# A change to a kernel

A Trainium2 kernel in Tile. Each change is traced through the code before it is run; then its result is given, and at the end why.

## The inputs

From the reference program:

~~~python
D_MODEL = 1024
BATCH = 1
SEQ = 256
DEPTH = 1
DEC_BATCH = 8
DEC_SEQ = 4
PAST_LEN = 1024
PAGE_SIZE = 128
D_PLE = 256
A_GROUPS = 4
A_WIDTH = 128
A_CHUNK = 128
A_DIM = A_GROUPS * A_WIDTH
B_HEADS = 8
B_HEAD_DIM = 64
B_DIM = B_HEADS * B_HEAD_DIM
MOBA_BLOCK = 256
MOBA_TOPK = 3
Q_BLOCK = 64
D_FF = 4 * D_MODEL
IN_DIM = 2 * A_DIM + 3 * B_DIM
EPS = 1e-6
kernel_name = "hymba_gmlp_moba_decode_step"
_drawn_inputs = setup_inputs
def setup_inputs(seed: int = 0) -> dict:
    key = jax.random.key(seed)
    ks = jax.random.split(key, 24)
    n_pages = PAST_LEN // PAGE_SIZE
    n_used = DEC_BATCH * n_pages
    n_pool = n_used + (n_used + 3) // 4
    f32 = jnp.float32
    nrm = lambda k, shp, sc: jax.random.normal(k, shp, f32) * sc
    gain = lambda k, shp: 1.0 + 0.05 * jax.random.normal(k, shp, f32)
    page_table = jax.random.permutation(ks[6], n_pool)[:n_used].reshape(DEC_BATCH, n_pages).astype(jnp.int32)
    return {
        "x_prompt": nrm(ks[0], (BATCH, SEQ, D_MODEL), 1.0),
        "x_sample": nrm(ks[1], (DEC_BATCH, DEC_SEQ, D_MODEL), 1.0),
        "p_prompt": nrm(ks[2], (DEPTH, BATCH, SEQ, D_PLE), 1.0),
        "p_sample": nrm(ks[3], (DEPTH, DEC_BATCH, DEC_SEQ, D_PLE), 1.0),
        "cache_k": nrm(ks[4], (DEPTH, n_pool, PAGE_SIZE, B_HEADS, B_HEAD_DIM), 1.0),
        "cache_v": nrm(ks[5], (DEPTH, n_pool, PAGE_SIZE, B_HEADS, B_HEAD_DIM), 1.0),
        "page_table": page_table,
        "ln1": gain(ks[7], (DEPTH, D_MODEL)),
        "w_in": nrm(ks[8], (DEPTH, D_MODEL, IN_DIM), D_MODEL ** -0.5),
        "a_v_norm": gain(ks[9], (DEPTH, A_GROUPS, A_WIDTH)),
        "a_ws": nrm(ks[10], (DEPTH, A_GROUPS, A_CHUNK, A_CHUNK), A_CHUNK ** -0.5),
        "a_bs": gain(ks[11], (DEPTH, A_GROUPS, A_CHUNK)),
        "q_norm": gain(ks[12], (DEPTH, B_HEAD_DIM)),
        "k_norm": gain(ks[13], (DEPTH, B_HEAD_DIM)),
        "w_out": nrm(ks[14], (DEPTH, A_DIM + B_DIM, D_MODEL), (A_DIM + B_DIM) ** -0.5),
        "ln2": gain(ks[15], (DEPTH, D_MODEL)),
        "w_up": nrm(ks[16], (DEPTH, D_MODEL, D_FF), D_MODEL ** -0.5),
        "w_down": nrm(ks[17], (DEPTH, D_FF, D_MODEL), D_FF ** -0.5),
        "ln3": gain(ks[18], (DEPTH, D_MODEL)),
        "w_ple_gate": nrm(ks[19], (DEPTH, D_MODEL, D_MODEL), D_MODEL ** -0.5),
        "w_ple_proj": nrm(ks[20], (DEPTH, D_PLE, D_MODEL), D_PLE ** -0.5),
        "ple_norm": gain(ks[21], (DEPTH, D_MODEL)),
    }
def setup_inputs(seed=0):
    import zlib
    import numpy as np
    out = dict(_drawn_inputs(seed))
    spreads = {}
    factors = {'a_bs': 2.705, 'q_norm': 8.0, 'ln3': 8.0, 'ple_norm': 3.587}
    for name, (base, spread) in spreads.items():
        noise = np.random.default_rng([zlib.crc32(name.encode()), seed]).standard_normal(out[name].shape)
        drawn = base * np.exp(spread * noise) if base else spread * noise
        out[name] = __import__('jax').numpy.asarray(drawn.astype(out[name].dtype))
    for name, factor in factors.items():
        out[name] = (out[name] * factor).astype(out[name].dtype)
    return out
~~~

## The kernel

This version passes the check below.

~~~python
from contextlib import ExitStack
import concourse.bass as bass
import concourse.tile as tile
from concourse import mybir
from concourse._compat import with_exitstack
F32 = mybir.dt.float32
F32R = mybir.dt.float32r
I32 = mybir.dt.int32
AF = mybir.ActivationFunctionType
OP = mybir.AluOpType
AX = mybir.AxisListType
N = 288
NP = 256
NS = 32
D = 1024
EPS = 1e-6
SCALE = 0.125
NEG = -1e30
NRAW = 4
NHI = 3
NKV = 4
NTMP = 10
LEAD = 8.0
N_IN = 20
NPOOL = 80
POOL_PAGES = (1, 4, 7)
ORDER = (
    "q q m q q k k k K k v v K v v a K a a a K u u u V u G G V G G V "
    "A - V A - K K A - K A - K o V o V V V o o O O O O"
).split()
@with_exitstack
def tile_decode_step(ctx: ExitStack, tc: tile.TileContext, w, xT, pT, kT, vP, pt, vec, const, aws, abd, abs_,
                     y_o, k_o, v_o, s_o):
    nc = tc.nc
    ctx.enter_context(tc.manual_schedule())
    pe, act, dve, pool, sp = nc.tensor, nc.scalar, nc.vector, nc.gpsimd, nc.sync
    sb = ctx.enter_context(tc.tile_pool(name="sb", bufs=1))
    ps = ctx.enter_context(tc.tile_pool(name="ps", bufs=1, space=bass.MemoryType.PSUM))
    uid = [0]
    def stile(shape, tag, bufs=1, dt=F32):
        uid[0] += 1
        return sb.tile(shape, dt, name=f"{tag}_{uid[0]}", tag=tag, bufs=bufs)
    def ptile(tag, bufs):
        uid[0] += 1
        return ps.tile([128, 512], F32, name=f"{tag}_{uid[0]}", tag=tag, bufs=bufs)
    def mm_ps():
        return ptile("mm", 3)
    def misc_ps():
        return ptile("misc", 3)
    def s_ps():
        return ptile("S", 2)
    def tmp():
        return stile([128, N], "tmp", NTMP)
    pt_sb = stile([1, 64], "pt", dt=I32)
    vec_sb = stile([128, 38], "vec")
    cst = stile([128, 476], "const")
    aws_sb = stile([128, 4, 128], "aws")
    abd_sb = stile([NS, 4, NS], "abd")
    abs_sb = stile([128, 4, 128], "abs")
    ones = stile([128, 128], "ones")
    eps = stile([128, 1], "eps")
    pool.dma_start(pt_sb, pt)
    pool.dma_start(vec_sb, vec)
    dve.memset(ones, 1.0)
    dve.memset(eps, EPS)
    heps = stile([128, 1], "heps")
    dve.memset(heps, -0.5 * EPS)
    ln1 = lambda k: vec_sb[:, k:k + 1]
    ln2 = lambda k: vec_sb[:, 8 + k:9 + k]
    ln3 = lambda k: vec_sb[:, 16 + k:17 + k]
    plen = lambda k: vec_sb[:, 24 + k:25 + k]
    avn = lambda k: vec_sb[:, 32 + k:33 + k]
    qng = vec_sb[:, 36:37]
    kng = vec_sb[:, 37:38]
    ident = cst[:, 0:128]
    cmask = cst[:, 128:256]
    blk = cst[:, 256:384]
    omask = cst[:, 384:448]
    hmask = cst[:, 448:456]
    sel = cst[:, 456:472]
    iota = cst[:, 472:476]
    h = stile([128, 8, N], "h")
    e = stile([128, 8, N], "e")
    T1 = stile([128, 4 * N], "T1")
    Qbd = stile([128, 4 * N], "T6")
    pool.memset(Qbd, 0.0)
    Qb = Qbd[:, :1024].rearrange("p (j b q h) -> p j b q h", j=4, b=8, q=4, h=8)
    NW = w.shape[0]
    raw, hi, lo = {}, {}, {}
    def load_w(c, parts=1):
        if c >= NW:
            return
        raw[c] = stile([128, 1024], "raw", NRAW)
        n = 1024 // parts
        for i in range(parts):
            sp.dma_start(raw[c][:, n * i:n * i + n], w[c][:, n * i:n * i + n])
    def split_hi(c, a=0, b=1024):
        if c >= NW:
            return
        if a == 0:
            hi[c] = stile([128, 1024], "hi", NHI, F32R)
        act.activation(hi[c][:, a:b], raw[c][:, a:b], AF.Copy)
    def split_lo(c, a=0, b=1024):
        if c >= NW:
            return
        if a == 0:
            lo[c] = stile([128, 1024], "lo", NHI, F32R)
        dve.tensor_tensor(lo[c][:, a:b], raw[c][:, a:b], hi[c][:, a:b].bitcast(F32), OP.subtract)
    kvt = {}
    pace = {"pe": 0.0, "dma": 0.0, "page": 0, "used": 0}
    def load_pages(us, tile_needed=-1):
        pace["pe"] += us
        while pace["page"] < 128:
            t, i = divmod(pace["page"], 8)
            if t >= pace["used"] + NKV or (t > tile_needed and pace["dma"] >= pace["pe"] + LEAD):
                return
            if i == 0:
                kvt[t] = stile([128, 4096], "kv", NKV)
            g, kind, n = t // 8, (t // 4) % 2, t % 4
            b4, j = i // 2, i % 2
            eng = pool if i in POOL_PAGES else sp
            idx = (4 * g + b4) * 8 + 2 * n + j
            page = eng.value_load(pt_sb[0:1, idx:idx + 1], min_val=0, max_val=NPOOL - 1)
            src = (vP if kind else kT)[bass.ds(page, 1)].rearrange("o p f -> p (o f)")
            eng.dma_start(kvt[t][:, 512 * i:512 * (i + 1)], src)
            pace["page"] += 1
            pace["dma"] += 0.73
    pending = []
    def resume(gen):
        r = next(gen, None)
        if r is not None:
            pending.append([r, gen])
    def due(n):
        while True:
            q = next((q for q in pending if q[0] == n), None)
            if q is None:
                return
            pending.remove(q)
            resume(q[1])
    def step(unit=None, weights=None, us=2.95):
        if weights is not None:
            split_hi(weights + 2)
        for q in pending:
            q[0] = q[0] - 1 if q[0] else 0
            if q[0] == 0:
                q[0] = -1
        due(-1)
        if unit is not None:
            resume(unit)
        if weights is not None:
            split_lo(weights + 2)
            load_w(weights + 2 + NRAW)
            pace["dma"] += 1.46
        load_pages(us)
        due(0)
    def drain():
        while pending:
            step()
    def mm3(out, wh, wl, xh, xl, start, stop):
        pe.matmul(out, lhsT=wh, rhs=xh, start=start, stop=False)
        pe.matmul(out, lhsT=wh, rhs=xl, start=False, stop=False)
        pe.matmul(out, lhsT=wl, rhs=xh, start=False, stop=stop)
    def split(dh, dl, src, scale=None):
        if scale is None:
            act.activation(dh, src, AF.Copy)
            dve.tensor_tensor(dl, src, dh.bitcast(F32), OP.subtract)
        else:
            act.activation(dh, src, AF.Copy, scale=scale)
            dve.scalar_tensor_tensor(dl, src, scale, dh.bitcast(F32), OP.mult, OP.subtract)
    def stat(src, lhsT):
        p = misc_ps()
        pe.matmul(p[:, :N], lhsT=lhsT, rhs=src, start=True, stop=True)
        return p[:, :N]
    def rsqrt_act(ss, count):
        y, v, y2 = tmp(), tmp(), tmp()
        act.activation(y, ss, AF.Abs_reciprocal_sqrt, bias=eps, scale=1.0 / count)
        act.activation(v, ss, AF.Identity, bias=heps, scale=-0.5 / count)
        act.activation(y2, y, AF.Square)
        return y, v, y2
    def rsqrt_dve(r, y, v, y2):
        dve.tensor_tensor(v, v, y2, OP.mult)
        dve.scalar_tensor_tensor(r, v, 1.5, y, OP.add, OP.mult)
    def g_rstd(name, acc):
        t = rsqrt_act(stat(acc, ones), D)
        yield 0
        st[name] = stile([128, N], "rs", 2)
        rsqrt_dve(st[name], *t)
    st = {}
    def k8(c, A, B, p=None):
        p = mm_ps() if p is None else p
        for k in range(8):
            s = slice(128 * k, 128 * k + 128)
            mm3(p[:, :N], hi[c][:, s], lo[c][:, s], A[:, k], B[:, k], k == 0, k == 7)
        return p[:, :N]
    p_sb = stile([128, 2, N], "T5")
    sp.dma_start(p_sb, pT)
    load_w(0, 2)
    sp.dma_start(h[:, 0:4], xT[:, 0:4])
    load_w(1)
    sp.dma_start(h[:, 4:8], xT[:, 4:8])
    load_w(2, 2)
    load_w(3)
    pool.dma_start(cst, const)
    ph = T1[:, :2 * N].bitcast(F32R).rearrange("p (k n) -> p k n", k=2)
    pl = T1[:, 2 * N:].bitcast(F32R).rearrange("p (k n) -> p k n", k=2)
    split(ph, pl, p_sb)
    for i in range(2):
        split_hi(0, 512 * i, 512 * i + 512)
        split_lo(0, 512 * i, 512 * i + 512)
    load_w(4)
    Ah = stile([128, 8, N], "Ah", dt=F32R)
    Al = stile([128, 8, N], "Al", dt=F32R)
    sqx = [stile([128, 4, N], "T2"), stile([128, 4, N], "T3")]
    xacc = [tmp(), tmp()]
    def x_split(i):
        for k in range(4 * i, 4 * i + 4):
            split(Ah[:, k], Al[:, k], h[:, k], ln1(k))
    ep = []
    def u_p(c):
        for j in range(4):
            p = [mm_ps, mm_ps, s_ps, misc_ps][j]()
            ep.append(p)
            for k in range(2):
                s = slice(512 * k + 128 * j, 512 * k + 128 * j + 128)
                mm3(p[:, :N], hi[c][:, s], lo[c][:, s], ph[:, k], pl[:, k], k == 0, k == 1)
    def e_copy(a, b):
        for m in range(a, b):
            act.activation(e[:, m], ep[m][:, :N], AF.Copy)
    u_p(0)
    x_split(0)
    split_hi(1)
    split_lo(1)
    load_w(5)
    e_copy(0, 1)
    u_p(1)
    x_split(1)
    for i in range(2):
        split_hi(2, 512 * i, 512 * i + 512)
        split_lo(2, 512 * i, 512 * i + 512)
    load_w(6)
    e_copy(1, 4)
    split_hi(3)
    split_lo(3)
    load_w(7)
    e_copy(4, 8)
    def g_x():
        for i in range(2):
            act.activation(sqx[i], h[:, 4 * i:4 * i + 4], AF.Square)
        yield 0
        for i in range(2):
            dve.tensor_reduce(xacc[i], sqx[i].rearrange("p k n -> p n k"), AX.X, OP.add)
        dve.tensor_tensor(xacc[0], xacc[0], xacc[1], OP.add)
        yield 2
        yield from g_rstd("r1", xacc[0])
    resume(g_x())
    def g_embed():
        acc = stile([128, N], "eacc")
        act.activation(acc, e[:, 0], AF.Square)
        for m in range(1, 8):
            yield 1
            q = tmp()
            act.activation(q, e[:, m], AF.Square)
            dve.tensor_tensor(acc, acc, q, OP.add)
        yield 1
        t = rsqrt_act(stat(acc, ones), D)
        yield 0
        r = stile([128, N], "rs", 2)
        rsqrt_dve(r, *t)
        for m in range(8):
            yield 1
            dve.scalar_tensor_tensor(e[:, m], e[:, m], plen(m), r, OP.mult, OP.mult)
    def in_tile(c, name, tag):
        j = (c - 2) % 4
        if j == 0:
            st[name] = stile([128, 4, N], tag)
        return j, st[name][:, j]
    def u_qk(c, name, tag, g):
        p = k8(c, Ah, Al, s_ps() if c == 3 else None)
        yield {2: 3, 3: 2}.get(c, 1)
        j, dst = in_tile(c, name, tag)
        dve.tensor_tensor(dst, p, st["r1"], OP.mult)
        sq = tmp()
        act.activation(sq, dst, AF.Square)
        yield 2 if c in (4, 5) else 1
        t = rsqrt_act(stat(sq, blk), 64)
        yield 0
        r = tmp()
        rsqrt_dve(r, *t)
        dve.scalar_tensor_tensor(dst, dst, g, r, OP.mult, OP.mult)
        if name == "q":
            for hh in range(2):
                pp = slice(64 * hh, 64 * hh + 64)
                src = dst[pp, NP:N].rearrange("p (b q) -> p b q", b=8)
                if hh:
                    act.activation(Qb[pp, j, :, :, 2 * j + hh], src, AF.Copy)
                else:
                    dve.tensor_copy(Qb[pp, j, :, :, 2 * j + hh], src)
        elif j == 3:
            yield 2
            act.dma_start(k_o, st["k"])
    def nat(src, dst_p, dst_s):
        p = misc_ps()
        for c in range(2):
            pe.transpose(p[:, 128 * c:128 * c + 128], src[:, 128 * c:128 * c + 128], ident)
        pe.transpose(p[0:NS, 256:384], src[:, NP:N], ident)
        act.activation(dst_p, p[:, 0:256].rearrange("p (c f) -> p c f", c=2), AF.Copy)
        act.activation(dst_s, p[0:NS, 256:384], AF.Copy)
    vn_p = stile([128, 2, 512], "vnp")
    vn_s = stile([NS, 512], "vns")
    def u_v(c):
        p = k8(c, Ah, Al)
        yield 1
        j, dst = in_tile(c, "v", "T4")
        dve.tensor_tensor(dst, p, st["r1"], OP.mult)
        yield 1
        f = slice(128 * j, 128 * j + 128)
        nat(dst, vn_p[:, :, f], vn_s[:, f])
        if j == 3:
            act.dma_start(v_o, st["v"])
    def u_a(c):
        p = k8(c, Ah, Al)
        yield 1
        j, dst = in_tile(c, "a", "T5")
        dve.tensor_tensor(dst, p, st["r1"], OP.mult)
        act.activation(dst, dst, AF.Gelu_apprx_tanh)
        sq = stile([128, 384], "PP" if j < 2 else "PPT", 2)[:, :N]
        act.activation(sq, dst, AF.Square)
        st[f"sq{j}"] = sq
        if j < 3:
            return
        for j in range(4):
            if j % 2 == 0:
                yield 1
            t = rsqrt_act(stat(st[f"sq{j}"], ones), 128)
            r = tmp()
            rsqrt_dve(r, *t)
            dst = st["a"][:, j]
            dve.scalar_tensor_tensor(dst, dst, avn(j), r, OP.mult, OP.mult)
        for j in range(4):
            if j % 2 == 0:
                yield 1
            t = stile([128, 384], "PP" if j < 2 else "PPT", 2)
            st[f"an{j}"] = t
            nat(st["a"][:, j], t[:, :256].rearrange("p (c f) -> p c f", c=2), t[0:NS, 256:384])
        yield 1
        act.dma_start(s_o, st["a"][:, :, NP:N])
    def u_u(c):
        p = k8(c, Ah, Al)
        yield 1
        j, dst = in_tile(c, "u", "T1")
        dve.tensor_tensor(dst, p, st["r1"], OP.mult)
        act.activation(dst, dst, AF.Gelu_apprx_tanh)
    def mix():
        if "m" not in st:
            st["m"] = (stile([128, 8, N], "Ah", dt=F32R), stile([128, 8, N], "Al", dt=F32R))
        return st["m"]
    def u_g(g):
        an = st[f"an{g}"]
        p = misc_ps()
        for c in range(2):
            pe.matmul(p[:, 128 * c:128 * c + 128], lhsT=an[:, 128 * c:128 * c + 128], rhs=aws_sb[:, g, :],
                      start=True, stop=True)
        pe.matmul(p[:, NP:N], lhsT=an[0:NS, 256:384], rhs=abd_sb[:, g, :], start=True, stop=True)
        yield 1
        Mh, Ml = mix()
        t = tmp()
        dve.tensor_tensor(t[:, :NP].rearrange("p (c t) -> p c t", c=2), p[:, :NP].rearrange("p (c t) -> p c t", c=2),
                          abs_sb[:, g:g + 1, :].to_broadcast([128, 2, 128]), OP.add)
        dve.tensor_tensor(t[:, NP:].rearrange("p (b t) -> p b t", b=8), p[:, NP:N].rearrange("p (b t) -> p b t", b=8),
                          abs_sb[:, g:g + 1, 0:4].to_broadcast([128, 8, 4]), OP.add)
        dve.tensor_tensor(t, t, st["u"][:, g], OP.mult)
        act.activation(Mh[:, g], t, AF.Copy)
        yield 0
        dve.tensor_tensor(Ml[:, g], t, Mh[:, g].bitcast(F32), OP.subtract)
    def u_A(j):
        qn, kn = st["q"], st["k"]
        S = []
        for hh in range(2):
            pp = slice(64 * hh, 64 * hh + 64)
            p = misc_ps()
            S.append(p)
            tp = (64 * hh, 0)
            pe.matmul(p[:, 0:128], lhsT=qn[pp, j, 0:128], rhs=kn[pp, j, 0:128], start=True, stop=False,
                      tile_position=tp)
            pe.matmul(p[:, 0:128], lhsT=ident, rhs=cmask, start=False, stop=True)
            pe.matmul(p[:, 256:512], lhsT=qn[pp, j, 128:256], rhs=kn[pp, j, 0:256], start=True, stop=False,
                      tile_position=tp)
            pe.matmul(p[:, 384:512], lhsT=ident, rhs=cmask, start=False, stop=True)
        yield 1
        mx = stile([128, 4], "pmx", 2)
        sm = stile([128, 4], "psm", 2)
        P = [stile([128, 384], "PP", 2) for _ in range(2)]
        for hh in range(2):
            dve.tensor_reduce(mx[:, 2 * hh:2 * hh + 1], S[hh][:, 0:128], AX.X, OP.max)
            dve.tensor_reduce(mx[:, 2 * hh + 1:2 * hh + 2], S[hh][:, 256:512], AX.X, OP.max)
        dve.tensor_scalar(mx, mx, -SCALE, None, op0=OP.mult)
        for hh in range(2):
            act.activation(P[hh][:, 0:128], S[hh][:, 0:128], AF.Exp, bias=mx[:, 2 * hh:2 * hh + 1], scale=SCALE,
                           accum_out=sm[:, 2 * hh:2 * hh + 1])
            act.activation(P[hh][:, 128:384], S[hh][:, 256:512], AF.Exp, bias=mx[:, 2 * hh + 1:2 * hh + 2],
                           scale=SCALE, accum_out=sm[:, 2 * hh + 1:2 * hh + 2])
        yield 0
        dve.reciprocal(sm, sm)
        for hh in range(2):
            dve.tensor_scalar(P[hh][:, 0:128], P[hh][:, 0:128], sm[:, 2 * hh:2 * hh + 1], None, op0=OP.mult)
            dve.tensor_scalar(P[hh][:, 128:384], P[hh][:, 128:384], sm[:, 2 * hh + 1:2 * hh + 2], None, op0=OP.mult)
        yield 1
        PT = []
        for hh in range(2):
            p = misc_ps()
            for c in range(3):
                pe.transpose(p[:, 128 * c:128 * c + 128], P[hh][:, 128 * c:128 * c + 128], ident)
            PT.append(stile([128, 384], "PPT", 2))
            if hh:
                dve.tensor_copy(PT[hh], p[:, 0:384])
            else:
                act.activation(PT[hh], p[:, 0:384], AF.Copy)
        yield 1
        Mh, Ml = mix()
        p = misc_ps()
        for hh in range(2):
            f = slice(128 * j + 64 * hh, 128 * j + 64 * hh + 64)
            pp = slice(64 * hh, 64 * hh + 64)
            pe.matmul(p[pp, 0:256], lhsT=vn_p[:, 0, f], rhs=PT[hh][:, 0:256], start=True, stop=False,
                      tile_position=(0, 64 * hh))
            pe.matmul(p[pp, 128:256], lhsT=vn_p[:, 1, f], rhs=PT[hh][:, 256:384], start=False, stop=True,
                      tile_position=(0, 64 * hh))
        yield 1
        split(Mh[:, 4 + j, :NP], Ml[:, 4 + j, :NP], p[:, 0:256])
    def u_K(t):
        g, n = t // 8, t % 4
        kt = kvt[t].rearrange("p (b j c s) -> p b j c s", b=4, j=2, c=4)
        if n % 2 == 0:
            st[f"S{n // 2}"] = s_ps()
        S = st[f"S{n // 2}"]
        c0 = 256 * (n % 2)
        for j in range(4):
            for b in range(4):
                q0 = 256 * j + 128 * g + 32 * b
                pe.matmul(S[32 * b:32 * b + 32, c0:c0 + 256].rearrange("p (j s) -> p j s", j=2),
                          lhsT=Qbd[:, q0:q0 + 32], rhs=kt[:, b, :, j, :],
                          start=j == 0, stop=j == 3, tile_position=(0, 32 * b))
        if n == 3:
            po = misc_ps()
            for j in range(4):
                pe.matmul(po[:, 0:NS], lhsT=Qbd[:, 256 * j + 128 * g:256 * j + 128 * g + 128],
                          rhs=st["k"][:, j, NP:N], start=j == 0, stop=j == 3)
        pace["used"] += 1
        yield 1
        if n == 0:
            st["bs"] = stile([128, 4], "bs", 2)
            st["bm"] = stile([128, 5], "bm", 2)
            st["ow"] = stile([128, NS], "ow", 2)
        bs, bm, ow = st["bs"], st["bm"], st["ow"]
        dve.tensor_reduce(bs[:, n:n + 1], S[:, c0:c0 + 256], AX.X, OP.add)
        dve.tensor_reduce(bm[:, n:n + 1], S[:, c0:c0 + 256], AX.X, OP.max)
        if n < 3:
            return
        S0, S1 = st["S0"], st["S1"]
        dve.tensor_tensor(ow, po[:, 0:NS], omask[:, 32 * g:32 * g + 32], OP.add)
        dve.tensor_reduce(bm[:, 4:5], ow, AX.X, OP.max)
        P = stile([128, 4 * N], "T4")
        s1 = stile([128, 8], "s1", 2)
        w4 = stile([128, 4], "w4", 2)
        b5 = stile([128, 5], "b5", 2)
        dve.tensor_reduce(s1[:, 0:1], bs, AX.X, OP.min)
        dve.scalar_tensor_tensor(w4, bs, s1[:, 0:1], iota, OP.is_le, OP.mult)
        dve.tensor_reduce(s1[:, 1:2], w4, AX.X, OP.max)
        dve.tensor_scalar(b5[:, 0:4], w4, s1[:, 1:2], NEG, op0=OP.is_equal, op1=OP.mult)
        dve.memset(b5[:, 4:5], 0.0)
        dve.tensor_tensor(bm, bm, b5, OP.add)
        dve.tensor_reduce(s1[:, 2:3], bm, AX.X, OP.max)
        dve.tensor_scalar(b5, b5, s1[:, 2:3], SCALE, op0=OP.subtract, op1=OP.mult)
        sm = stile([128, 5], "sm", 2)
        for n in range(4):
            act.activation(P[:, 256 * n:256 * n + 256], (S0, S1)[n // 2][:, 256 * (n % 2):256 * (n % 2) + 256],
                           AF.Exp, bias=b5[:, n:n + 1], scale=SCALE, accum_out=sm[:, n:n + 1])
        act.activation(P[:, 1024:1056], ow, AF.Exp, bias=b5[:, 4:5], scale=SCALE, accum_out=sm[:, 4:5])
        yield 0
        rs = stile([128, 1], "rsum", 2)
        dve.tensor_reduce(rs, sm, AX.X, OP.add)
        dve.reciprocal(rs, rs)
        st[f"rs{g}"] = rs
        yield 1
        PT = stile([128, 4 * N], "PT")
        for i in range(2):
            p = misc_ps()
            for c in range(4):
                pe.transpose(p[:, 128 * c:128 * c + 128], P[:, 512 * i + 128 * c:512 * i + 128 * c + 128], ident)
            if i:
                dve.tensor_copy(PT[:, 512 * i:512 * i + 512], p)
            else:
                act.activation(PT[:, 512 * i:512 * i + 512], p, AF.Copy)
        p = misc_ps()
        pe.transpose(p[0:NS, 0:128], P[:, 1024:1056], ident)
        dve.tensor_copy(PT[0:NS, 1024:1152], p[0:NS, 0:128])
        st[f"PT{g}"] = PT
    def u_V(t):
        g, n = t // 8, t % 4
        PT, vt = st[f"PT{g}"], kvt[t]
        if n == 0:
            st["O"] = s_ps()
            for b in range(4):
                pe.matmul(st["O"][32 * b:32 * b + 32, :], lhsT=PT[0:NS, 1024 + 32 * b:1056 + 32 * b], rhs=vn_s,
                          start=True, stop=False, tile_position=(0, 32 * b))
        O = st["O"]
        for j in range(2):
            for b in range(4):
                c = 128 * (2 * n + j) + 32 * b
                v0 = 512 * (2 * b + j)
                pe.matmul(O[32 * b:32 * b + 32, :], lhsT=PT[:, c:c + 32], rhs=vt[:, v0:v0 + 512],
                          start=False, stop=n == 3 and j == 1, tile_position=(0, 32 * b))
        pace["used"] += 1
        if n < 3:
            return
        yield 1
        Om = stile([128, 4 * N], "T4")[:, :512]
        dve.scalar_tensor_tensor(Om.rearrange("p (h d) -> p h d", h=8), O.rearrange("p (h d) -> p h d", h=8),
                                 st[f"rs{g}"], hmask[:, :, None].to_broadcast([128, 8, 64]), OP.mult, OP.mult)
        yield 1
        Mh, Ml = mix()
        p = misc_ps()
        for j in range(4):
            pe.matmul(p[:, 16 * j:16 * j + 16], lhsT=Om[:, 128 * j:128 * j + 128], rhs=sel, start=True, stop=True)
        yield 1
        tk = slice(NP + 16 * g, NP + 16 * g + 16)
        split(Mh[:, 4:8, tk], Ml[:, 4:8, tk], p[:, 0:64].rearrange("p (j t) -> p j t", j=4))
    def u_out(c, half):
        Mh, Ml = mix()
        i = (c - 22) % 4
        P = []
        for jj in range(2):
            p = mm_ps()
            P.append(p)
            for k in range(4):
                s = slice(256 * k + 128 * jj, 256 * k + 128 * jj + 128)
                mm3(p[:, :N], hi[c][:, s], lo[c][:, s], Mh[:, 4 * half + k], Ml[:, 4 * half + k], k == 0, k == 3)
        yield 1
        for jj in range(2):
            m = 2 * i + jj
            dve.tensor_tensor(h[:, m], h[:, m], P[jj][:, :N], OP.add)
            if half:
                if jj == 0:
                    st[f"L{i}"] = stile([128, 4 * N], f"T{i + 1}")
                t = st[f"L{i}"].bitcast(F32R).rearrange("p (k s n) -> p k s n", k=2, s=2)
                residual(m, t[:, jj, 0], t[:, jj, 1], ln2(m), pool if 0 < m < 7 else dve)
    def residual(m, dh, dl, g, eng):
        split(dh, dl, h[:, m], g)
        if m == 0:
            st["acc"] = stile([128, N], "acc", 1)
            act.activation(st["acc"], h[:, m], AF.Square)
        else:
            q = tmp()
            act.activation(q, h[:, m], AF.Square)
            eng.tensor_tensor(st["acc"], st["acc"], q, OP.add)
    def mask_aws():
        pool.dma_start(aws_sb, aws)
        pool.dma_start(abd_sb, abd)
        pool.dma_start(abs_sb, abs_.partition_broadcast(128))
        pool.affine_select(out=aws_sb, in_=aws_sb, pattern=[[0, 4], [1, 128]], compare_op=OP.is_ge, fill=0.0, base=0,
                           channel_multiplier=-1)
        pool.affine_select(out=abd_sb, in_=abd_sb, pattern=[[0, 4], [1, NS]], compare_op=OP.is_ge, fill=0.0, base=0,
                           channel_multiplier=-1)
    wn, kn, cnt = 2, 0, {"g": 0, "A": 0}
    units = {
        "q": lambda c: u_qk(c, "q", "T2", qng), "k": lambda c: u_qk(c, "k", "T3", kng), "v": u_v, "a": u_a,
        "u": u_u, "o": lambda c: u_out(c, 0), "O": lambda c: u_out(c, 1),
    }
    for op in ORDER:
        if op in units:
            step(units[op](wn), wn)
            wn += 1
        elif op in "KV":
            load_pages(0, kn)
            step((u_K if op == "K" else u_V)(kn), us=2.1)
            kn += 1
        elif op in "GA":
            step((u_g if op == "G" else u_A)(cnt.setdefault(op, 0)), us=1.0 if op == "G" else 2.0)
            cnt[op] += 1
        elif op == "-":
            step(us=1.0)
        elif op == "m":
            mask_aws()
    hid = []
    for s in range(4):
        t = stile([128, 4096], "kv", NKV)
        hid += [t[:, 2 * N * i:2 * N * i + 2 * N] for i in range(7)]
    for nm in ("T5", "T6"):
        t = stile([128, 4 * N], nm)
        hid += [t[:, 2 * N * i:2 * N * i + 2 * N] for i in range(2)]
    hid = [t.bitcast(F32R).rearrange("p (s n) -> p s n", s=2) for t in hid]
    class Parts:
        def __init__(self, s):
            self.s = s
        def __getitem__(self, ix):
            k = ix[1]
            return st[f"L{k // 2}"].bitcast(F32R).rearrange("p (k s n) -> p k s n", k=2, s=2)[:, k % 2, self.s]
    def u_up(c, m):
        if m == 1:
            yield from ()
        p = k8(c, Parts(0), Parts(1))
        yield 2 if m == 0 else 1
        t, r = tmp(), tmp()
        dve.tensor_tensor(t, p, st["r2"], OP.mult)
        dve.scalar_tensor_tensor(r, t, 0.0, t, OP.max, OP.mult)
        act.activation(hid[m][:, 0], r, AF.Copy)
        yield 0
        dve.tensor_tensor(hid[m][:, 1], r, hid[m][:, 0].bitcast(F32), OP.subtract)
    def rstd_at(n, name):
        yield n
        yield from g_rstd(name, st["acc"])
    def u_dn(c, m, kg):
        if kg == 0:
            st["dp"] = mm_ps()
        p = st["dp"]
        for k in range(8):
            s = slice(128 * k, 128 * k + 128)
            x = hid[8 * kg + k]
            mm3(p[:, :N], hi[c][:, s], lo[c][:, s], x[:, 0], x[:, 1], kg == 0 and k == 0, kg == 3 and k == 7)
        if kg < 3:
            return
        yield 1
        dve.tensor_tensor(h[:, m], h[:, m], p[:, :N], OP.add)
        residual(m, Gh[:, m], Gl[:, m], ln3(m), dve)
    def u_gate(c, m):
        p = k8(c, Gh, Gl)
        yield 2 if m == 0 else 1
        t = tmp()
        dve.tensor_tensor(t, p, st["r3"], OP.mult)
        act.activation(t, t, AF.Sigmoid)
        dve.tensor_tensor(t, t, e[:, m], OP.mult)
        dve.tensor_tensor(h[:, m], t, h[:, m], OP.add)
        sp.dma_start(y_o[:, m], h[:, m])
    for m in range(32):
        if m == 1:
            resume(rstd_at(1, "r2"))
        step(u_up(wn, m), wn)
        wn += 1
    Gh = stile([128, 8, N], "Ah", dt=F32R)
    Gl = stile([128, 8, N], "Al", dt=F32R)
    for m in range(8):
        for kg in range(4):
            if (m, kg) == (0, 2):
                resume(g_embed())
            step(u_dn(wn, m, kg), wn)
            wn += 1
    for m in range(8):
        if m == 1:
            resume(rstd_at(1, "r3"))
        step(u_gate(wn, m), wn)
        wn += 1
    drain()
def _constants():
    import numpy as np
    c = np.zeros((128, 476), np.float32)
    i = np.arange(128)
    c[:, 0:128] = np.eye(128)
    c[:, 128:256] = np.where(i[None, :] <= i[:, None], 0.0, NEG)
    c[:, 256:384] = (i[:, None] // 64 == i[None, :] // 64)
    b4, q = i // 32, (i % 32) // 8
    for g in range(2):
        key = np.arange(32)
        ok = (key[None, :] // 4 == (4 * g + b4)[:, None]) & (key[None, :] % 4 <= q[:, None])
        c[:, 384 + 32 * g:416 + 32 * g] = np.where(ok, 0.0, NEG)
    c[:, 448:456] = (i[:, None] % 8 == np.arange(8)[None, :])
    c[:, 456:472] = (i[:, None] // 8 == np.arange(16)[None, :])
    c[:, 472:476] = np.arange(1, 5)[None, :]
    return c
def kernel(x_prompt, x_sample, p_prompt, p_sample, cache_k, cache_v, page_table,
           ln1, w_in, a_v_norm, a_ws, a_bs, q_norm, k_norm, w_out,
           ln2, w_up, w_down, ln3, w_ple_gate, w_ple_proj, ple_norm):
    import numpy as np
    import concourse.bacc as _bacc
    from concourse.bass_utils import run_bass_kernel_spmd as _run
    A = lambda a: np.asarray(a)
    x = np.concatenate([A(x_prompt).reshape(NP, D), A(x_sample).reshape(NS, D)])
    p = np.concatenate([A(p_prompt).reshape(NP, 256), A(p_sample).reshape(NS, 256)])
    feat = lambda a: a.T.reshape(-1, 128, N).transpose(1, 0, 2)
    def chunks(m, kt, nf):
        a = A(m)
        a = a.reshape(a.shape[0] // (128 * kt), kt, 128, a.shape[1] // nf, nf)
        return a.transpose(3, 0, 2, 1, 4).reshape(-1, 128, 1024)
    wi = A(w_in)[0]
    cols = [wi[:, s:s + 512] for s in (1024, 1536, 2048, 512, 0)]
    wo = A(w_out)[0]
    wall = np.concatenate(
        [chunks(A(w_ple_proj)[0], 2, 512)] + [chunks(c, 8, 128) for c in cols]
        + [chunks(wo[:512], 4, 256), chunks(wo[512:], 4, 256), chunks(A(w_up)[0], 8, 128),
           chunks(A(w_down)[0], 8, 128), chunks(A(w_ple_gate)[0], 8, 128)])
    kc = A(cache_k)[0].reshape(NPOOL, 128, 4, 2, 64).transpose(0, 3, 4, 2, 1).reshape(NPOOL, 128, 512)
    vc = A(cache_v)[0].reshape(NPOOL, 128, 512)
    c8 = lambda a: A(a).reshape(-1, 128).T
    vec = np.concatenate([c8(ln1), c8(ln2), c8(ln3), c8(ple_norm), A(a_v_norm)[0].T,
                          np.tile(A(q_norm)[0], 2)[:, None], np.tile(A(k_norm)[0], 2)[:, None]], axis=1)
    ws = A(a_ws)[0]
    aws = ws.transpose(2, 0, 1)
    abd = np.zeros((8, 4, 4, 8, 4), np.float32)
    for b in range(8):
        abd[b, :, :, b, :] = ws[:, :4, :4].transpose(2, 0, 1)
    ins = {
        "w": wall, "xT": feat(x), "pT": feat(p), "kT": kc, "vP": vc,
        "pt": A(page_table).reshape(1, 64), "vec": vec, "const": _constants(),
        "aws": aws, "abd": abd.reshape(NS, 4, NS), "abs": A(a_bs)[0],
    }
    ins = {k: np.ascontiguousarray(v) for k, v in ins.items()}
    outs = {"y_o": (128, 8, N), "k_o": (128, 4, N), "v_o": (128, 4, N), "s_o": (128, 4, NS)}
    nc = _bacc.Bacc("TRN2", target_bir_lowering=False, num_devices=1)
    args = [nc.dram_tensor(k, v.shape, mybir.dt.from_np(v.dtype), kind="ExternalInput").ap() for k, v in ins.items()]
    args += [nc.dram_tensor(k, s, F32, kind="ExternalOutput").ap() for k, s in outs.items()]
    with tile.TileContext(nc) as tc:
        tile_decode_step(tc, *args)
    r = _run(nc, [ins], core_ids=[0]).results[0]
    tok = lambda a: np.ascontiguousarray(np.asarray(a).transpose(2, 1, 0).reshape(a.shape[2], -1))
    y, k, v, s = (tok(r[n]) for n in outs)
    return (y[:NP].reshape(1, NP, D), y[NP:].reshape(8, 4, D),
            k[:NP].reshape(1, 1, NP, 8, 64), v[:NP].reshape(1, 1, NP, 8, 64),
            k[NP:].reshape(1, 8, 4, 8, 64), v[NP:].reshape(1, 8, 4, 8, 64),
            s.reshape(1, 8, 4, 4, 128))
~~~

## The check

Each version is built for the chip and then run in the instruction-level simulator with its race detector on. The run must end, and the outputs must be finite and agree with the reference within bounds. A version can fail by a data race, a semaphore race, a deadlock, NaN or inf, wrong values, a read of memory that it has not written, or a refusal by the build. The simulator fills memory that was never written with NaN and refuses most reads of bytes that still belong to an earlier tile. Tile gives a tile its slot at its first write; tiles of one tag take their slots in the order in which the code first writes them, while other ready work may be reordered; a deadlock over slots is found when the kernel is built. The race detector takes semaphore waits and drains, with what follows from them, as order. Queue order serves between TensorE's matmuls and transposes, except in the row-tile case below; on another engine it does not order a compute instruction's write after an earlier compute instruction's read, whatever the distance. It also counts as data races, when nothing orders them, two engines on one PSUM bank and 32-partition quadrant, reads included; two matmuls from different row tiles of one tiling mode into one bank and quadrant; and two Pool instructions in which different Q7 cores both read or both write the same 16 partitions, the cores being counted from each operand's start partition. A wait on an engine's compute instruction covers its earlier compute instructions. Most reads of SBUF or PSUM bytes last written under another tensor's name are refused, padding included.

## Change 1, to the kernel above

~~~diff
--- before.py
+++ after.py
@@ -25,8 +25,8 @@
 NPOOL = 80
 POOL_PAGES = (1, 4, 7)
 ORDER = (
-    "q q m q q k k k K k v v K v v a K a a a K u u u V u G G V G G V "
-    "A - V A - K K A - K A - K o V o V V V o o O O O O"
+    "q q m q q k k k K k v K v v K v K u u u V u a V a a V a V - - - G G K G G K "
+    "A K A K A A - V o V o V o V o - - O O O O"
 ).split()
 @with_exitstack
 def tile_decode_step(ctx: ExitStack, tc: tile.TileContext, w, xT, pT, kT, vP, pt, vec, const, aws, abd, abs_,
@@ -129,22 +129,21 @@
     def resume(gen):
         r = next(gen, None)
         if r is not None:
-            pending.append([r, gen])
-    def due(n):
+            pending.append([int(r), 2 if r == 0 else int(2 * r) % 2, gen])
+    def due(phase):
         while True:
-            q = next((q for q in pending if q[0] == n), None)
+            q = next((q for q in pending if q[0] == 0 and q[1] == phase), None)
             if q is None:
                 return
             pending.remove(q)
-            resume(q[1])
+            resume(q[2])
     def step(unit=None, weights=None, us=2.95):
         if weights is not None:
             split_hi(weights + 2)
         for q in pending:
-            q[0] = q[0] - 1 if q[0] else 0
-            if q[0] == 0:
-                q[0] = -1
-        due(-1)
+            q[0] = max(q[0] - 1, 0)
+        due(0)
+        due(1)
         if unit is not None:
             resume(unit)
         if weights is not None:
@@ -152,7 +151,7 @@
             load_w(weights + 2 + NRAW)
             pace["dma"] += 1.46
         load_pages(us)
-        due(0)
+        due(2)
     def drain():
         while pending:
             step()
@@ -250,7 +249,7 @@
         for i in range(2):
             dve.tensor_reduce(xacc[i], sqx[i].rearrange("p k n -> p n k"), AX.X, OP.add)
         dve.tensor_tensor(xacc[0], xacc[0], xacc[1], OP.add)
-        yield 2
+        yield 2.5
         yield from g_rstd("r1", xacc[0])
     resume(g_x())
     def g_embed():
@@ -261,7 +260,7 @@
             q = tmp()
             act.activation(q, e[:, m], AF.Square)
             dve.tensor_tensor(acc, acc, q, OP.add)
-        yield 1
+        yield 1.5
         t = rsqrt_act(stat(acc, ones), D)
         yield 0
         r = stile([128, N], "rs", 2)
@@ -281,7 +280,7 @@
         dve.tensor_tensor(dst, p, st["r1"], OP.mult)
         sq = tmp()
         act.activation(sq, dst, AF.Square)
-        yield 2 if c in (4, 5) else 1
+        yield 2.5 if c in (4, 5) else 1.5
         t = rsqrt_act(stat(sq, blk), 64)
         yield 0
         r = tmp()
@@ -312,7 +311,7 @@
         yield 1
         j, dst = in_tile(c, "v", "T4")
         dve.tensor_tensor(dst, p, st["r1"], OP.mult)
-        yield 1
+        yield 1.5
         f = slice(128 * j, 128 * j + 128)
         nat(dst, vn_p[:, :, f], vn_s[:, f])
         if j == 3:
@@ -328,17 +327,18 @@
         st[f"sq{j}"] = sq
         if j < 3:
             return
+        for i in range(2):
+            yield 1.5
+            ts = [rsqrt_act(stat(st[f"sq{j}"], ones), 128) for j in (2 * i, 2 * i + 1)]
+            yield 0
+            for j in (2 * i, 2 * i + 1):
+                r = tmp()
+                rsqrt_dve(r, *ts[j % 2])
+                dst = st["a"][:, j]
+                dve.scalar_tensor_tensor(dst, dst, avn(j), r, OP.mult, OP.mult)
         for j in range(4):
             if j % 2 == 0:
-                yield 1
-            t = rsqrt_act(stat(st[f"sq{j}"], ones), 128)
-            r = tmp()
-            rsqrt_dve(r, *t)
-            dst = st["a"][:, j]
-            dve.scalar_tensor_tensor(dst, dst, avn(j), r, OP.mult, OP.mult)
-        for j in range(4):
-            if j % 2 == 0:
-                yield 1
+                yield 1.5
             t = stile([128, 384], "PP" if j < 2 else "PPT", 2)
             st[f"an{j}"] = t
             nat(st["a"][:, j], t[:, :256].rearrange("p (c f) -> p c f", c=2), t[0:NS, 256:384])
@@ -389,7 +389,11 @@
         yield 1
         mx = stile([128, 4], "pmx", 2)
         sm = stile([128, 4], "psm", 2)
-        P = [stile([128, 384], "PP", 2) for _ in range(2)]
+        if j % 2:
+            t = stile([128, 4 * N], "T5")
+            P = [t[:, 0:384], t[:, 384:768]]
+        else:
+            P = [stile([128, 384], "PP", 2) for _ in range(2)]
         for hh in range(2):
             dve.tensor_reduce(mx[:, 2 * hh:2 * hh + 1], S[hh][:, 0:128], AX.X, OP.max)
             dve.tensor_reduce(mx[:, 2 * hh + 1:2 * hh + 2], S[hh][:, 256:512], AX.X, OP.max)
@@ -404,18 +408,21 @@
         for hh in range(2):
             dve.tensor_scalar(P[hh][:, 0:128], P[hh][:, 0:128], sm[:, 2 * hh:2 * hh + 1], None, op0=OP.mult)
             dve.tensor_scalar(P[hh][:, 128:384], P[hh][:, 128:384], sm[:, 2 * hh + 1:2 * hh + 2], None, op0=OP.mult)
-        yield 1
-        PT = []
+        yield 1.5
+        if j % 2:
+            t = stile([128, 4 * N], "T1")
+            PT = [t[:, 0:384], t[:, 384:768]]
+        else:
+            PT = [stile([128, 384], "PPT", 2) for _ in range(2)]
         for hh in range(2):
             p = misc_ps()
             for c in range(3):
                 pe.transpose(p[:, 128 * c:128 * c + 128], P[hh][:, 128 * c:128 * c + 128], ident)
-            PT.append(stile([128, 384], "PPT", 2))
             if hh:
                 dve.tensor_copy(PT[hh], p[:, 0:384])
             else:
                 act.activation(PT[hh], p[:, 0:384], AF.Copy)
-        yield 1
+        yield 1.5
         Mh, Ml = mix()
         p = misc_ps()
         for hh in range(2):
@@ -481,7 +488,7 @@
         dve.tensor_reduce(rs, sm, AX.X, OP.add)
         dve.reciprocal(rs, rs)
         st[f"rs{g}"] = rs
-        yield 1
+        yield 2.5
         PT = stile([128, 4 * N], "PT")
         for i in range(2):
             p = misc_ps()
@@ -517,7 +524,7 @@
         Om = stile([128, 4 * N], "T4")[:, :512]
         dve.scalar_tensor_tensor(Om.rearrange("p (h d) -> p h d", h=8), O.rearrange("p (h d) -> p h d", h=8),
                                  st[f"rs{g}"], hmask[:, :, None].to_broadcast([128, 8, 64]), OP.mult, OP.mult)
-        yield 1
+        yield 1.5
         Mh, Ml = mix()
         p = misc_ps()
         for j in range(4):
@@ -607,7 +614,7 @@
         yield 0
         dve.tensor_tensor(hid[m][:, 1], r, hid[m][:, 0].bitcast(F32), OP.subtract)
     def rstd_at(n, name):
-        yield n
+        yield n + 0.5
         yield from g_rstd(name, st["acc"])
     def u_dn(c, m, kg):
         if kg == 0:
@@ -681,7 +688,7 @@
         a = a.reshape(a.shape[0] // (128 * kt), kt, 128, a.shape[1] // nf, nf)
         return a.transpose(3, 0, 2, 1, 4).reshape(-1, 128, 1024)
     wi = A(w_in)[0]
-    cols = [wi[:, s:s + 512] for s in (1024, 1536, 2048, 512, 0)]
+    cols = [wi[:, s:s + 512] for s in (1024, 1536, 2048, 0, 512)]
     wo = A(w_out)[0]
     wall = np.concatenate(
         [chunks(A(w_ple_proj)[0], 2, 512)] + [chunks(c, 8, 128) for c in cols]
~~~

### Trace

1. The diff, hunk by hunk.
- `ORDER`: new op sequence. It moves uses of tags T1, T4, T5, PP, PPT, kv, S, misc and mm in time.
- `resume`/`due`/`step`: entries become `[count, phase, gen]`. Integer yields of 1 or more run in `due(0)`, half yields in `due(1)` after them, and `yield 0` in `due(2)` at the step's end.
- `g_x`, `g_embed`, `u_qk`, `u_v`, `rstd_at`, the V tail and the A tail: yields become half values.
- `u_a`: paired stats with a `yield 0`, six `tmp` tiles live at once.
- `u_A`: odd j takes P from T5 and PT from T1; PT tiles are created before the loop.
- `u_K`: `yield 2.5` before PT.
- `cols`: the last two column blocks are swapped (0, then 512).

2. Op counts. q, k, v, u, a, o and O occur four times each; K and V run as 4 K, 4 V, 4 K, 4 V, matching `(t // 4) % 2`; G and A occur four times each. u now takes c=14..17 and a takes c=18..21, and the columns are u (0) then a (512). `(c - 2) % 4` starts both at 0, so the weights match.

3. Steps numbered (m is no step): q 1-4, k 5-7, K0 8, k 9, v 10, K1 11, v 12-13, K2 14, v 15, K3 16, u 17-19, V4 20, u 21, a 22, V5 23, a 24-25, V6 26, a 27, V7 28, dashes 29-31, G 32-33, K8 34, G 35-36, K9 37, A0 38, K10 39, A1 40, K11 41, A2 42, A3 43, dash 44, V12 45, o/V 46-52, dashes 53-54, O 55-58.

4. Is r1 ready? `resume(g_x())` leaves `[0, 2]`, so it runs at the end of step 1 rather than its start. Its `yield 2.5` becomes `[2, 1]`, which falls due in step 3; `yield 0` then sets `st["r1"]` at the end of step 3. c=2 yields 3 in step 1, c=3 yields 2 in step 2, c=4 yields 1 in step 3: all read it in step 4.

5. Is Qbd complete for K0? c=5 runs step 4, step 5, then `[2, 1]` gives step 7, and the Qb copy comes at its end. K0 is step 8. k9 normalises at the end of step 11; `po` reads `st["k"]` in step 16. Both hold.

6. Tag tmp, 10 slots. Step 5 peak: sq of c=4 and c=5, six from two rsqrt calls, one r: 9. `u_a` step 29: six plus one r: 7. Both fit.

7. The a path. a21 is step 27, its tail step 28, stats 29 and 30, nat 31 (an0, an1) and 32 (an2, an3), `s_o` 33. G0 in unit 32 reads an0; G2 in 35 reads an2. sq0 and sq1 are read in 29 before an0 and an1 take PP; sq2 and sq3 in 30 before an2 and an3 take PPT.

8. Odd A. A1's P takes T5 in step 41; `st["a"]` was last read by `s_o` in 33. Its PT takes T1 in 42; `st["u"]` was last read by G3's tail in 37. A3: T5 in 44 after A1's transposes in 42, T1 in 45 after A1's matmuls in 43. Slices 0:384 and 384:768 lie inside 1152 columns. No overlap.

9. PSUM. misc peaks at 3 in step 43 (A1's output plus A3's two scores), read in step 44 `due(0)` before the transposes of `due(1)`. Tag S: O of V4 takes the slot of S0, read in 17; K8 takes S1's, K10 takes O's, read in 29; V12's O follows the Exp reads of 42. No over-subscription.

10. Tag T4, one slot: `st["v"]`, P(g0), Om, P(g1), Om, L3. Does P(g0) come after the last access of `st["v"]`? v13 is unit step 15. Step 16 `due(0)` does its multiply and reaches `yield 1.5`, giving `[1, 1]`. K3 is unit step 16 and reaches `yield 1`, giving `[1, 0]`.

11. In step 17 both counts reach 0. `due(0)` resumes K3 first: `P = stile([128, 4 * N], "T4")`, then `act.activation(P[:, 256 * n:...], ... AF.Exp ...)`, the first write. Only then does `due(1)` resume v13: `nat(dst, ...)` transposes `st["v"][:, 3]`, and `act.dma_start(v_o, st["v"])` reads the whole tile. Under the former single due pass, v13 would have stood ahead of K3 in `pending`; the phases invert the pair.

12. P's first Exp therefore needs the slot of `st["v"]`, whose release needs `v_o`'s DMA. That DMA is issued from ACT behind the Exp. The ScalarE queue is strict FIFO according to the Trainium skill's PSUM page, and `tc.manual_schedule()` suggests that the written order is kept. The Exp waits for the release, the release for the DMA, and the DMA for the Exp: a cycle. Moving the ready nat and `v_o` ahead of the Exp would open it; how far `manual_schedule` allows that is not printed.

13. The other T4 handovers: P(g0) is read in 19 and Om is written in 29; Om is read in 30 and P(g1) is written in 42; P(g1) is read in 44 and Om in 52; the last Om is read in 53 and L3 comes after 58. PT (g0) is last read in 28 and rewritten in 44. The MLP's `rstd_at` sets r2 at the end of m=1, and u_up m=0 reads it at m=2.

14. Weighing: arithmetic, columns and the remaining lifetimes hold. The one fault is the T4 handover in step 17, a slot cycle on ACT that the build should find, certain if the written order stands. The forecast is a deadlock, with some doubt left for reordering of ready work.

Verdict before the run: it deadlocks (chance of passing: 32 in 100).

### Result

The version deadlocked.

~~~text
DeadlockException: Deadlock detected!
Tile T4_167_1324 (needed by I-1337, InstActivation from kernel.py::483) is waiting for a slot of tag 'T4' of pool 'sb' (bufs=1); all of that tag's slots are held by T4_142_990.
Tile raw_182_1444 (needed by I-1445, InstDMACopy from kernel.py::96) is waiting for a slot of tag 'raw' of pool 'sb' (bufs=4); all of that tag's slots are held by raw_152_1087, raw_156_1140, raw_164_1254, raw_175_1376.
If the tiles on a line above must be live at the same time, raise bufs= for their tag or give some of them another tag.
  line 717, in kernel: with tile.TileContext(nc) as tc:
~~~

## Trying a fix

Trace steps 10 to 12 found this. `T4_167_1324` is P of K3, `I-1337` its first Exp, and `T4_142_990` is `st["v"]`. The raw line is likely downstream. `u_v`'s `yield 1.5` inverts the pair, so v13 returns to the earlier phase.

~~~diff
--- before.py
+++ after.py
@@ -312,5 +312,5 @@
         j, dst = in_tile(c, "v", "T4")
         dve.tensor_tensor(dst, p, st["r1"], OP.mult)
-        yield 1.5
+        yield 1 if j == 3 else 1.5
         f = slice(128 * j, 128 * j + 128)
         nat(dst, vn_p[:, :, f], vn_s[:, f])
~~~

In step 16 `due(0)` queues v13 as `[1, 0]` before K3 is appended, so step 17 runs the transposes and `v_o` before P's first write. The misc count is then `po` plus one tile from `nat`, within three. The later T4 handovers are steps apart, and tmp peaks at 9 of 10. A second fault hidden behind this early deadlock is the remaining risk; the recounted tags and PSUM slots make it small. Chance of passing: 88 in 100.

The patched version passed the check.

The run confirms that moving v13's tail to `due(0)` removes the slot deadlock, and no second fault showed; the patched version was not run on a chip. The patch cures the fault for the check. It gives up the half-step phase for the last v unit alone. Giving K3's tail the half yield would also leave it behind v13 in `pending`; no run tested that.

## Why change 1 failed

The deciding rule, that a tile gets its slot at its first write and that tiles of one tag are first written in code order, comes from the check. The slot is single through the default `bufs=1` in `stile`. The kernel before the change kept the two tiles apart by distance: last v unit in step 14, its `nat` and `v_o` in 16, K3 in 20, its Exp in 21.

On a chip. The build stops while the instructions are being ordered, so no program exists and nothing reaches a chip.

The trace in hindsight. Steps 10 to 12 decided it, and the recount of steps 15, 16 and 17 agrees with them. Step 12 left open how far `manual_schedule` may reorder; the result shows that nothing was moved ahead to open the cycle. The trace named no second fault, and the pass of the patched version fits the remaining lifetimes it had closed.

To carry over. When a change gives deferred pieces of work new phases and moves operations closer together, list for each tag the last uses of the tile that must give up its slot and the first write of the tile that needs it, in issue order, especially where both fall in the same step on one in-order queue.
